# A change to a kernel

A Trainium2 kernel in Tile. Each change is traced through the code before it is run; then its result is given, and at the end why.

## The inputs

From the reference program:

~~~python
D_MODEL = 1024
BATCH = 1
SEQ = 256
DEPTH = 2
N_MIXERS = 2
N_SUBLAYERS = 3
ATTN_HEADS = 8
ATTN_HEAD_DIM = D_MODEL // (2 * ATTN_HEADS)
ATTN_V_DIM = 2 * ATTN_HEAD_DIM
Q_BLOCK = 128
NUM_BUCKETS = 32
MAX_DISTANCE = 128
HGRN_EXPAND = 128
HGRN_HEADS = D_MODEL // HGRN_EXPAND
HGRN_FORGET_DIM = HGRN_HEADS * HGRN_EXPAND
HGRN_HEAD_V = D_MODEL // HGRN_HEADS
HGRN_CHUNK = 64
D_FF = 2816
N_ATTN_LAYERS = (DEPTH + 1) // 2
N_HGRN_LAYERS = DEPTH // 2
EPS = 1e-6
N_ATTN_LAYERS_2 = (DEPTH + 1) // 2
N_CONV_LAYERS = DEPTH // 2
RMS_EPS = 1e-6
HEAD_DIM = 64
N_Q_HEADS = D_MODEL // HEAD_DIM
N_KV_HEADS = 4
GROUP = N_Q_HEADS // N_KV_HEADS
WINDOW = 128
ROT_DIM = HEAD_DIM // 4
ROPE_THETA = 500000.0
QKV_DIM = (N_Q_HEADS + 2 * N_KV_HEADS) * HEAD_DIM
NEG_INF = -1e30
CONV_WIDTH = 3
PEER_HEADS = 8
N_KEYS = 128
N_EXPERTS = N_KEYS * N_KEYS
PEER_TOPK = 16
QUERY_DIM = 256
QUERY_HALF = QUERY_DIM // 2
TOKEN_BLOCK = 128
_drawn_inputs = setup_inputs
def setup_inputs(seed=0):
    out = dict(first_inputs(seed))
    for name, value in second_inputs(seed + 1).items():
        if name != "x":
            out[name + "_2"] = value
    return out
def setup_inputs(seed=0):
    import zlib
    import numpy as np
    out = dict(_drawn_inputs(seed))
    spreads = {}
    factors = {'norm_g': 3.098,
     'attn_q_gain': 8.0,
     'attn_k_gain': 8.0,
     'attn_subln_gain': 5.699,
     'hgrn_out_gain': 8.0,
     'norm_ffn_2': 19.325,
     'attn_q_norm_2': 4.54,
     'attn_k_norm_2': 3.767,
     'attn_sinks_2': 34.984}
    for name, (base, spread) in spreads.items():
        noise = np.random.default_rng([zlib.crc32(name.encode()), seed]).standard_normal(out[name].shape)
        drawn = base * np.exp(spread * noise) if base else spread * noise
        out[name] = jnp.asarray(drawn.astype(out[name].dtype))
    for name, factor in factors.items():
        out[name] = (out[name] * factor).astype(out[name].dtype)
    return out
~~~

## The kernel

This version passes the check below. Parts that the changes do not touch are left out, as marked.

~~~python
import math
from contextlib import ExitStack
import numpy as np
import concourse.bass as bass
import concourse.tile as tile
from concourse import mybir
F32 = mybir.dt.float32
F32R = mybir.dt.float32r
F16 = mybir.dt.float16
U32 = mybir.dt.uint32
I32 = mybir.dt.int32
AF = mybir.ActivationFunctionType
OP = mybir.AluOpType
AX = mybir.AxisListType
P = 128
T = 256
D = 1024
KD = D // P
# ... lines 19 to 49 left out
        o += n
_par_layout()
# ... lines 52 to 58 stand in the diff
def _con_layout():
    o = 0
# ... lines 61 to 66 left out
def constants():
# ... lines 68 to 77 left out
    for m in range(384):
        d = 255 - m
        if d < 0:
            hot[32, m] = 1.0
            continue
# ... lines 83 to 92 left out
    fr = np.float32(500000.0) ** (-np.arange(0, 16, 2, dtype=np.float32) / np.float32(16))
    ang = np.arange(T, dtype=np.float32)[None, :] * fr[:, None]
# ... lines 95 to 107 left out
        n = 1 << i
        lev[:, i + 1] = (s // (2 * n) == t // (2 * n)) & (s % (2 * n) < n) & (t % (2 * n) >= n)
# ... lines 110 to 122 stand in the diff
    def after(self, n, fn):
        self.pending.append((self.ticks + n, self.seq, fn))
        self.seq += 1
    def go(self, chain):
        try:
# ... lines 128 to 148 stand in the diff
            for name, n, *first in WEIGHTS[s]:
                w += [("w", name, i) for i in range(sum(first), sum(first) + n)]
# ... lines 151 to 161 left out
        for i, x in enumerate(w):
            if i >= early:
                plan.append(x)
            s = x[1].split("_")[0]
# ... lines 166 to 168 left out
            while owed >= 1.0 and ada:
                plan.append(ada.pop(0))
# ... lines 171 to 173 left out
        for x in reversed(plan):
            stage = x[1].split("_")[0] if x[0] == "w" else stage
            self.owner.append(stage)
# ... lines 177 to 188 left out
    def open_stage(self, stack, s):
        self.stage, self.more, self.turn = s, {}, {}
        for kind, n in zip(("raw", "whi", "wlo"), MORE.get(s, ())):
            self.more[kind] = (stack.enter_context(self.tc.tile_pool(name=f"{s}_{kind}", bufs=n)), n)
# ... lines 193 to 216 left out
    def proc_next(self):
# ... lines 218 to 234 left out
        else:
            scr = self.adap.tile([P, PIECE], F32, name="ada_scr")
            nc.vector.scalar_tensor_tensor(scr, t, 1.0, self.cact, op0=OP.mult, op1=OP.mult,
                                           accum_out=self.mod[:, i:i + 1])
            self.ada_done.add(i)
# ... lines 240 to 244 left out
    def take(self, name, i, held=0):
# ... lines 246 to 248 left out
        while self.n_w <= c + self.upcoming() - held and self.proc_next():
            pass
        h, l, n, j = self.split_w.pop(c)
        assert (n, j) == (name, i), (n, j, name, i)
        return h.rearrange("p (a b) -> p a b", b=P), l.rearrange("p (a b) -> p a b", b=P)
    def need_ada(self, cols):
        while not all(c in self.ada_done for c in cols):
            assert self.plan[self.n_proc][0] == "a" or self.n_take == 0, self.plan[self.n_proc]
            self.proc_next()
    def banks(self, **roles):
        self.stats = None
        self.roles = {r: list(b) for r, b in roles.items()}
        self.role_turn = dict.fromkeys(roles, 0)
    def bank(self, role):
        ids = self.roles[role]
        i = ids[self.role_turn[role] % len(ids)]
        self.role_turn[role] += 1
        return self.psum.tile([P, 512], F32, name=f"bank{i}")
    def mm3(self, ps, h, l, ah, al, first, last, skip=False):
        mm = self.nc.tensor.matmul
        mm(ps, h, ah, start=first, stop=False, skip_group_check=skip)
        mm(ps, h, al, start=False, stop=False, skip_group_check=skip)
        mm(ps, l, ah, start=False, stop=last, skip_group_check=skip)
    def par(self, name, i=None, n=1):
        o, e = PAR[name]
        return self.params[:, o:e] if i is None else self.params[:, o + i:o + i + n]
    def halves(self, hi, lo, x):
        self.nc.scalar.activation(hi, x, AF.Copy)
        self.nc.vector.tensor_sub(lo, x, hi.bitcast(F32))
    def rsqrt(self, ms):
        v = self.nc.vector
        n = ms.shape[-1]
        r = self.wk.tile([P, 3, 8], F32, name="rsq", bufs=3)
        x, y, b = r[:, 0, :n], r[:, 1, :n], r[:, 2, :n]
        v.tensor_scalar(x, ms, EPS, None, op0=OP.add)
        v.tensor_scalar(b.bitcast(I32), x.bitcast(I32), 1, None, op0=OP.logical_shift_right)
        v.tensor_scalar(y.bitcast(I32), b.bitcast(I32), -1.0, float(0x5f3759df), op0=OP.mult, op1=OP.add)
        v.tensor_scalar(x, x, -0.5, None, op0=OP.mult)
        for _ in range(3):
            v.tensor_mul(b, y, y)
# ... lines 289 to 302 stand in the diff
        return y
    def token_stats(self, ps, sq, w, n):
        for tt in range(2):
            self.nc.tensor.matmul(ps[:, tt * n:tt * n + n], sq[:, tt * P:tt * P + P], w, start=True, stop=True)
    def token_rows(self, ps, rs):
        for tt in range(2):
            self.nc.tensor.matmul(ps[:, tt * P:tt * P + P], rs[:, tt:tt + 1].to_broadcast([P, P]), self.ident,
                                  start=True, stop=True)
    def lead(self, s, ks=slice(0, KD)):
# ... lines 312 to 328 left out
        nc.vector.scalar_tensor_tensor(col(self.gain, 0), col(self.gain, 0), 1.0, col(self.params, g0),
                                       op0=OP.add, op1=OP.mult)
# ... lines 331 to 339 left out
    def squares(self, j):
# ... lines 341 to 344 left out
        else:
            sq = self.wk.tile([P, T], F32, name="sq", bufs=2)
            nc.scalar.activation(sq, self.xt[:, j], AF.Square)
            nc.vector.tensor_add(self.ss, self.ss, sq)
    def squares_pe(self, j):
# ... lines 350 to 352 left out
        sq = self.wk.tile([P, T], F32, name="sq", bufs=2)
# ... lines 354 to 357 left out
    def add(self, j, y, gate):
        if gate is None:
            self.nc.vector.tensor_add(self.xt[:, j], y, self.xt[:, j])
        else:
            self.nc.vector.scalar_tensor_tensor(self.xt[:, j], y, gate[:, j:j + 1], self.xt[:, j],
                                                op0=OP.mult, op1=OP.add)
        if self.next is None:
            self.nc.sync.dma_start(self.out[j], self.xt[:, j])
# ... lines 366 to 396 left out
    def rstd_rows(self, y):
        row = self.bank("ms")
        self.token_rows(row, y)
        self.rs = self.wk.tile([P, T], F32, name="ss", bufs=1)
# ... lines 401 to 409 left out
    def normed_pair(self, names):
# ... lines 411 to 416 left out
        def normed(k):
            if k < KD - 1:
                scaled(k + 1)
            xh, xl, t = self.xh[:, k, :T], self.xl[:, k, :T], ts.pop(k)
            if shift is None:
                self.halves(xh, xl, t)
            else:
                nc.scalar.activation(xh, t, AF.Identity, bias=shift[:, k:k + 1])
                nc.vector.scalar_tensor_tensor(xl, t, shift[:, k:k + 1], xh.bitcast(F32),
                                               op0=OP.add, op1=OP.subtract)
        return self.pair(names, T, "n", normed)
    def enter(self, names, dest):
# ... lines 429 to 432 left out
        ps.append(self.features(*names[2], self.cols, "e"))
        self.rstd_rows(y)
        ps.append(self.features(*names[3], self.cols, "e"))
        two = self.normed_pair(names[4:6])
        self.ahead = 100
        return [self.complete(p, d) for p, d in zip(ps, dest)] + two
# ... lines 439 to 447 left out
    def features(self, name, i, cols=T, role="p"):
        h, l = self.take(name, i)
        ps = self.bank(role)
# ... lines 451 to 466 stand in the diff
                    self.lead(self.next)
            h, l = self.take(name, k)
# ... lines 469 to 480 stand in the diff
        for k in range(KD):
            h, l = self.take(name, k)
            h, l = h.rearrange("p a b -> p (a b)"), l.rearrange("p a b -> p (a b)")
            for tt in range(2):
                if tt == 1:
                    self.tick()
                s = slice(tt * P, tt * P + P)
                for part, (x, ws) in enumerate(((self.xh, (h, l)), (self.xl, (h,)))):
                    for w in ws:
                        for f in range(2):
                            mm(acc[2 * tt + f], x[:, k, s], w[:, f * 512:f * 512 + 512],
                               start=k == 0 and part == 0 and w is h, stop=k == KD - 1 and part == 1)
            self.tick()
        for i in range(4):
            self.nc.scalar.activation(dest[:, i // 2, (i % 2) * 512:(i % 2) * 512 + 512], acc[i], AF.Copy)
    def ffn(self, s):
        nc, wk = self.nc, self.wk
        layer, sub = SUB[s]
        self.banks(p=range(4), x=range(4, 8), e=range(4), n=[4, 5], ms=[6, 7])
        with self.tc.tile_pool(name=s, bufs=1) as pool:
# ... lines 501 to 508 left out
            un = [pool.tile([P, T], F32, name="un", bufs=4) for _ in range(4)]
# ... lines 510 to 517 left out
            if self.next is not None:
                self.lead(self.next)
            i = 0
            for j in range(KD):
                py = self.bank("x")
# ... lines 523 to 528 left out
    def stat_cols(self, n):
        if self.stats is None:
            self.stats, self.stat_turn = self.bank("st"), 0
# ... lines 532 to 534 left out
    def head_norm(self, items):
        nc = self.nc
        sqs, xs = [], []
        for ps, gain, dest in items:
            sq = self.hn.tile([P, T], F32, name="hsq", bufs=6)
            nc.scalar.activation(sq, ps[:, :T], AF.Square)
            x = self.hn.tile([P, T], F32, name="hx", bufs=8)
# ... lines 542 to 557 stand in the diff
                nc.tensor.matmul(b[:, i * T + tt * P:i * T + tt * P + P], w[:, 2 * i + tt], self.ident,
# ... lines 559 to 569 stand in the diff
    def transposed_av(self, p, aT):
        nc = self.nc
        tr = self.bank("t")
# ... lines 573 to 575 left out
        nc.scalar.activation(aT, tr[:, :384], AF.Copy)
    def prepare_attn1(self, dram):
# ... lines 578 to 592 left out
        for h in range(8):
            ps = self.bank("x")
# ... lines 595 to 599 left out
        nc.gpsimd.dma_start(bias, bass.AP(tensor=spill.tensor, offset=spill.offset + 127,
                                          ap=[[8 * 384 - 1, P], [384, 8], [1, T]]))
        for i in range(2):
            pr = self.prep.tile([P, 64], F32, name="pr")
            nc.vector.scalar_tensor_tensor(pr, pl[:, i * 128:i * 128 + 64], 1.0,
                                           pl[:, i * 128 + 64:i * 128 + 128], op0=OP.mult, op1=OP.mult,
                                           accum_out=lam[:, i:i + 1])
        nc.scalar.activation(lam[:, 2:4], lam[:, 0:2], AF.Exp)
        nc.vector.tensor_sub(lam[:, 4:5], lam[:, 3:4], lam[:, 2:3])
        nc.vector.tensor_scalar(lam[:, 5:6], lam[:, 4:5], -init, None, op0=OP.add)
    def attn1(self, s):
        nc, wk, tc = self.nc, self.wk, self.tc
        H = 8
        with tc.tile_pool(name="attn1", bufs=1) as pool, tc.tile_pool(name="attn1w", bufs=2) as work, \
                tc.tile_pool(name="attn1n", bufs=2) as self.hn:
            self.banks(p=[0, 1], st=[2], r=[3], s=[4], t=[4], o=[5], e=[0, 1, 3, 4], n=[5, 2], ms=[6, 7], acc=[0, 1, 6, 7])
# ... lines 616 to 620 left out
            un = [pool.tile([P, T], F32, name="un", bufs=4) for _ in range(4)]
# ... lines 622 to 624 left out
            qT = pool.tile([P, H, T], F32, name="qT")
            kT = pool.tile([P, H, T], F32, name="kT")
            oh = pool.tile([P, H, T], F32R, name="oh")
            ol = pool.tile([P, H, T], F32R, name="ol")
# ... lines 629 to 635 stand in the diff
                for c in range(2):
                    r = slice(64 * c, 64 * c + 64)
                    ps = self.bank("s")
                    nc.tensor.matmul(ps[:, 0:128], qT[r, h, 0:128], kT[r, h, 0:128], start=True, stop=True)
                    nc.tensor.matmul(ps[:, 128:384], qT[r, h, 128:256], kT[r, h, :], start=True, stop=True)
                    for qt, w in rows:
                        nc.vector.tensor_tensor_reduce(out=p[:, c, w], in0=ps[:, w],
                                                       in1=bias[:, h] if qt else bias[:, h, 128:256],
# ... lines 644 to 655 stand in the diff
                    nc.vector.tensor_scalar(p[:, 1, w], p[:, 1, w], z[:, 14 + qt:15 + qt], None, op0=OP.mult)
# ... lines 657 to 668 stand in the diff
                nc.tensor.matmul(o[:, 128:256], v[:, 1, c], aT[:, 256:384], start=False, stop=True)
                sq = self.hn.tile([P, T], F32, name="hsq", bufs=6)
# ... lines 671 to 682 stand in the diff
            self.after(4, lambda: self.go(head(0, *first[0:2])))
            self.after(8, lambda: self.go(head(1, *first[2:4])))
            self.tokens_v("attn1_v", v)
            valued.append(True)
            self.roles.update(r=[3, 6], s=[4, 7])
            for h in range(3, H):
                q = self.features("attn1_qk", 2 * h)
                self.tick()
                k = self.features("attn1_qk", 2 * h + 1)
                self.go(head(h, q, k))
                self.tick()
            self.out_proj("attn1_o", oh, ol, lambda: self.gate(*SUB[s], 1.0), lambda k: k in done, r=[3], s=[4])
    def hgrn(self, s):
        nc, wk, tc = self.nc, self.wk, self.tc
        H = 8
        with tc.tile_pool(name="hgrn", bufs=1) as pool, tc.tile_pool(name="hgrnw", bufs=2) as work, \
                tc.tile_pool(name="hgrnn", bufs=2) as self.hn:
            self.banks(p=[0, 1], x=[2, 3], s=[2, 3, 6, 7], o=[4], st=[5], r=[4], e=range(4), n=[4, 5], ms=[6, 7], acc=[0, 1, 6, 7])
# ... lines 701 to 704 left out
            S = pool.tile([P, H, 4, P], F32, name="S")
            nc.gpsimd.memset(S, 0.0)
            hog = pool.tile([P, 8], F32, name="hog")
            nc.vector.tensor_scalar(hog, self.par("hog"), -0.5, None, op0=OP.mult)
            un = [pool.tile([P, T], F32, name="un", bufs=4) for _ in range(4)]
# ... lines 710 to 714 left out
            lk = pool.tile([P, H, T], F32, name="lk")
            oh = pool.tile([P, H, T], F32R, name="oh")
            ol = pool.tile([P, H, T], F32R, name="ol")
            sg = pool.tile([P, H, T], F32, name="sg")
            def gates(h, f):
                e = work.tile([P, T], F32, name="e", bufs=3)
# ... lines 721 to 727 stand in the diff
                yield 1
                known.add(h)
            def parts(hs):
# ... lines 731 to 734 left out
                u = work.tile([P, n], F32, name="u", bufs=1)
                nc.vector.tensor_sub(u, kk, gg)
                view = lambda t, l: t.rearrange("p (b l) -> p b l", l=l)
                ch = lambda t: view(t, 64)
                gc, uc, qc = ch(gg), ch(u), ch(qq)
                last = lambda c: gc[:, c::4, 63:64].to_broadcast([P, 4, 64])
# ... lines 741 to 747 stand in the diff
                    m = work.tile([P, n], F32, name="m", bufs=4)
                    mv, uv, gv, qv = (view(t, 2 * L) for t in (m, u, gg, qq))
# ... lines 750 to 774 stand in the diff
                    mc = ch(m)
                    nc.vector.tensor_add(mc[:, 0::4], uc[:, 0::4], last(0))
                    nc.vector.tensor_add(mc[:, 1::4], uc[:, 1::4], last(1))
# ... lines 778 to 789 stand in the diff
                                         start=True, stop=True)
                    nc.scalar.activation(S[:, hs:hs + 4, 1], ps.rearrange("p (a b) -> p a b", b=P), AF.Copy)
                    scored.update((hs, hs + 2))
                def add_scores(i, a, b):
                    for hp in range(2):
                        ps = self.bank("s")
                        for x in range(4):
                            o = (hp * 4 + x) * P
                            nc.tensor.matmul(ps[:, x * P:x * P + P], a[:, o:o + P], b[:, o:o + P],
                                             start=True, stop=True)
                        h0 = hs + 2 * hp
                        dst = S[:, h0:h0 + 2].rearrange("p h (b w) s -> p (h b) w s", w=2)[:, :, 0]
# ... lines 802 to 808 stand in the diff
                    while len(known) < hs + 4:
                        yield 1
                    for f in parts(hs):
                        self.go(f())
                        yield PACE
# ... lines 814 to 819 stand in the diff
                nc.tensor.matmul(o[:, 0:256], v[:, 0, c], sh[:, 0:256], start=True, stop=False)
                nc.tensor.matmul(o[:, 128:256], v[:, 1, c], sh[:, 256:384], start=False, stop=True)
                sq = self.hn.tile([P, T], F32, name="hsq", bufs=4)
# ... lines 823 to 834 stand in the diff
                e = wk.tile([P, T], F32, name="t", bufs=3)
                nc.scalar.activation(e, gp[:, :T], AF.Exp, scale=-1.0)
# ... lines 837 to 839 left out
                gated.add(h)
                return
                yield
            def heads():
                for h in range(H):
                    while h // 2 * 2 not in scored or h not in gated or h - len(done) >= 5:
                        yield 1
                    self.go(head(h))
                    yield 1
            def keep(h, p):
                nc.scalar.activation(q[:, h], p[:, :T], AF.Copy)
            keep(2, first[5])
            for n, h in ((0, 2), (2, 0), (4, 1)):
                self.after(n, lambda h=h: self.go(gates(h, first[2 * h])))
                self.after(n + 1, lambda h=h: h == 2 or keep(h, first[2 * h + 1]))
            self.run_due()
            self.go(groups())
            for h in range(3, H):
                f = self.features("hgrn_fq", 2 * h)
                self.go(gates(h, f))
                self.tick()
                keep(h, self.features("hgrn_fq", 2 * h + 1))
                self.tick()
# ... lines 863 to 865 left out
            self.go(heads())
            for h in range(H):
                gp = self.features("hgrn_g", h)
                self.go(silu(h, gp))
                self.tick()
            self.roles.update(s=[3], r=[2])
            self.out_proj("hgrn_o", oh, ol, lambda: self.gate(*SUB[s], 1.0), lambda k: k in done)
    def attn2(self, s):
        nc, wk, tc = self.nc, self.wk, self.tc
        with tc.tile_pool(name="attn2", bufs=1) as pool, tc.tile_pool(name="attn2w", bufs=2) as work, \
                tc.tile_pool(name="attn2n", bufs=2) as self.hn:
            self.banks(p=[0, 1], v=[0, 1], st=[4], r=[5, 2], s=[6, 3], t=[7], o=[7], e=range(4), n=[4, 5], ms=[6, 7], acc=[0, 1, 2, 3])
# ... lines 878 to 887 left out
            acc = [self.bank("e") for _ in range(2)]
            for i in range(2):
                h, l = (x.rearrange("p a b -> p (a b)") for x in self.take("attn2_v", i))
                for kk in range(4):
                    k = 4 * i + kk
                    c = slice(kk * 256, kk * 256 + 256)
                    for tt in range(2):
                        r = slice(tt * P, tt * P + P)
                        for x, w in ((self.xh, h), (self.xh, l), (self.xl, h)):
                            nc.tensor.matmul(acc[tt][:, :256], x[:, k, r], w[:, c], start=k == 0 and x is self.xh
                                             and w is h, stop=k == KD - 1 and x is self.xl)
            rstd = self.rstd()
            self.ahead = AHEAD
            un = [pool.tile([P, T], F32, name="un", bufs=2) for _ in range(2)]
            first = [self.features("attn2_kq", 0, T, "e")]
            self.rstd_rows(rstd)
            first.append(self.features("attn2_kq", 1, T, "e"))
# ... lines 905 to 910 left out
            qT = pool.tile([P, 8, T], F32, name="qT")
            kT = pool.tile([P, 2, T], F32, name="kT")
            oh = pool.tile([P, 8, T], F32R, name="oh")
            ol = pool.tile([P, 8, T], F32R, name="ol")
            made = [0] * 8
            done = set()
# ... lines 917 to 923 stand in the diff
                nc.vector.tensor_mul(a, x, cst["cos"])
                b = work.tile([P, T], F32, name="rb", bufs=3)
                nc.vector.tensor_mul(b, r, cst["sin"])
# ... lines 927 to 935 stand in the diff
                r = slice(64 * c, 64 * c + 64)
                kt = kT[r, j // 4]
                sink = self.par("sinks", qh)
                p = work.tile([P, 384], F32, name="p", bufs=9)
                z = work.tile([P, 10], F32, name="z", bufs=9)
                ps = self.bank("s")
                nc.tensor.matmul(ps[:, 0:128], qT[r, j, 0:128], kt[:, 0:128], start=True, stop=True)
                nc.tensor.matmul(ps[:, 128:384], qT[r, j, 128:256], kt, start=True, stop=True)
                rng = ((0, slice(0, 128), cst["win"][:, 128:256]), (1, slice(128, 384), cst["win"]))
                for qt, w, msk in rng:
# ... lines 946 to 966 stand in the diff
                for c in range(2):
                    w = slice(64 * (2 * (j // 4) + c), 64 * (2 * (j // 4) + c) + 64)
                    r = slice(64 * c, 64 * c + 64)
                    nc.tensor.matmul(o[r, 0:256], v[:, 0, w], aT[:, c, 0:256], start=True, stop=False)
                    nc.tensor.matmul(o[r, 128:256], v[:, 1, w], aT[:, c, 256:384], start=False, stop=True)
                nc.scalar.activation(oh[:, j], o[:, :T], AF.Copy)
                nc.vector.tensor_sub(ol[:, j], o[:, :T], oh[:, j].bitcast(F32))
                done.add(j)
            def chain(i, ps):
                self.go(rotated(ps, qg[:, 1:2] if i < 2 else qg[:, 0:1], kT[:, i] if i < 2 else qT[:, i - 2], i - 2))
            for i in range(10):
                chain(i, first[i] if i < 4 else self.features("attn2_kq", i))
                if i > 3:
                    self.tick()
            self.out_proj("attn2_o", oh, ol, None, lambda k: k in done, r=[5], s=[6])
    def conv(self, s):
        nc, wk, tc = self.nc, self.wk, self.tc
        self.banks(p=range(4), x=range(4, 8), acc=range(4), e=range(4), n=[4, 5], ms=[6, 7])
        with tc.tile_pool(name="conv", bufs=1) as pool, tc.tile_pool(name="convw", bufs=2) as work:
            un = [pool.tile([P, T], F32, name="un", bufs=4) for _ in range(4)]
            first = self.enter([("conv_in", i) for i in range(6)], un)
            part = lambda i: first[i] if i < 6 else self.features("conv_in", i)
            oh = pool.tile([P, 8, T], F32R, name="oh")
            ol = pool.tile([P, 8, T], F32R, name="ol")
            for j in range(8):
                cp, up = part(3 * j), part(3 * j + 1)
                c = work.tile([P, T], F32, name="c")
                nc.scalar.activation(c, cp[:, :T], AF.Copy)
                z = work.tile([P, T], F32, name="z")
                nc.vector.tensor_mul(z, up[:, :T], c)
                y = work.tile([P, T], F32, name="y")
                w = [self.par("conv", t * 8 + j) for t in range(3)]
                nc.vector.tensor_scalar(y, z, w[2], None, op0=OP.mult)
                nc.vector.scalar_tensor_tensor(y[:, 1:], z[:, :T - 1], w[1], y[:, 1:], op0=OP.mult, op1=OP.add)
# ... lines 1001 to 1005 left out
    def peer(self, s):
# ... lines 1007 to 1009 left out
        NJ, WAIT = 128, 1000.0
        self.banks(p=range(4), x=range(4, 8), acc=range(4), e=range(4), n=[4, 5], ms=[6, 7])
        with tc.tile_pool(name=s, bufs=1) as pool, tc.tile_pool(name=s + "g", bufs=2) as self.gp:
            slots = pool.tile([P, NJ, T], F32, name="slots")
            flat = slots.rearrange("p j t -> p (j t)")
            end = [NJ * T]
# ... lines 1016 to 1018 left out
            qT = scratch(4096).rearrange("p (a t) -> p a t", t=T)
# ... lines 1020 to 1034 left out
            ready = [0]
# ... lines 1036 to 1183 left out
            def work(us):
# ... lines 1185 to 1242 left out
    def build(self):
        nc, tc, ctx = self.nc, self.tc, self.ctx
# ... lines 1245 to 1248 left out
        self.psum = pool("psum", 1, space=bass.MemoryType.PSUM)
# ... lines 1250 to 1260 left out
        self.ones_p = const.tile([P, 1], F32, name="ones_p")
# ... lines 1262 to 1274 left out
        nc.scalar.dma_start(self.cact, bass.AP(tensor=c.tensor, offset=c.offset, ap=[[0, P], [1, D]]))
# ... lines 1276 to 1303 left out
        for s, self.next in zip(self.stages, self.stages[1:] + [None]):
# ... lines 1305 to 1372 left out
def kernel(**inputs):
# ... lines 1374 to 1377 left out
    aps = {k: nc.dram_tensor(k, x.shape, mybir.dt.from_np(x.dtype), kind="ExternalInput").ap()
# ... lines 1379 to 1385 left out
~~~

## The check

Each version is built for the chip and then run in the instruction-level simulator with its race detector on. The run must end, and the outputs must be finite and agree with the reference within bounds. A version can fail by a data race, a semaphore race, a deadlock, NaN or inf, wrong values, a read of memory that it has not written, or a refusal by the build. The simulator fills memory that was never written with NaN and refuses most reads of bytes that still belong to an earlier tile. Tile gives a tile its slot at its first write; tiles of one tag take their slots in the order in which the code first writes them, while other ready work may be reordered; a deadlock over slots is found when the kernel is built.

## Change 1, to the kernel above

~~~diff
--- before.py
+++ after.py
@@ -52,7 +52,7 @@
 BASE = {"raw": 3, "whi": 3, "wlo": 3}
 BUDGET = 1.3
 PACE = 2
-LAG = 1
+BACKLOG = 3.0
 AHEAD = 4
 NPAR = PAR["lam"][0]
 CON = {}
@@ -110,13 +110,108 @@
     put("lev", lev.reshape(P, -1))
     put("reset", np.broadcast_to((k % 64 != 0), (P, 256)))
     return c
+class Forecast:
+    HOP = 0.15
+    def __init__(self):
+        self.clock = dict(pe=0.0, act=0.0, dve=0.0, dma=0.0)
+        self.uses = {}
+        self.slots = {}
+    @staticmethod
+    def place(ap):
+        t = ap.tensor
+        dims = [tuple(d) for d in ap.ap]
+        lo = ap.offset % dims[0][0] if dims[0][0] else 0
+        hi = lo + sum(st * (n - 1) for st, n in dims[1:]) + 1
+        return t, lo, hi
+    def entries(self, ap):
+        t, lo, hi = self.place(ap)
+        name = t.name
+        if name not in self.uses:
+            meta = getattr(t, "tag_meta", None)
+            before = 0.0
+            if meta is not None:
+                ring = self.slots.setdefault(t.tag, [])
+                if len(ring) >= meta.bufs:
+                    before = max([0.0] + [x for u in self.uses[ring[-meta.bufs]] for x in u[2:4]])
+                ring.append(name)
+            self.uses[name] = [[0, 1 << 30, before, before]]
+        whole = str(getattr(t, "_space", "")).endswith(bass.MemoryType.PSUM)
+        return name, lo, hi, [u for u in self.uses[name] if whole or (u[0] < hi and lo < u[1])]
+    def ready(self, ap):
+        return max([0.0] + [u[2] for u in self.entries(ap)[3]]) + self.HOP
+    def add(self, engine, cost, outs, ins):
+        at = self.clock[engine]
+        touched = []
+        for ap in ins:
+            e = self.entries(ap)
+            at = max([at] + [u[2] + (self.HOP if u[4:] != [engine] else 0.0) for u in e[3]])
+            touched.append((e, 3))
+        for ap in outs:
+            e = self.entries(ap)
+            at = max([at] + [max(u[2:4]) + (self.HOP if u[4:] != [engine] else 0.0) for u in e[3]])
+            touched.append((e, 2))
+        end = at + cost
+        self.clock[engine] = end
+        for (name, lo, hi, _), field in touched:
+            for u in self.uses[name]:
+                if u[0] == lo and u[1] == hi:
+                    u[field] = max(u[field], end)
+                    u[4:] = [engine]
+                    break
+            else:
+                u = [lo, hi, 0.0, 0.0, engine]
+                u[field] = end
+                self.uses[name].append(u)
+class Seen:
+    def __init__(self, engine, name, forecast):
+        self.engine, self.name, self.forecast = engine, name, forecast
+    def __getattr__(self, op):
+        real = getattr(self.engine, op)
+        if not callable(real):
+            return real
+        def call(*args, **kw):
+            result = real(*args, **kw)
+            is_ap = lambda x: hasattr(x, "tensor") and hasattr(x, "offset")
+            outs = [kw[k] for k in ("out", "accum_out") if k in kw and is_ap(kw[k])]
+            ins = [x for x in args if is_ap(x)] + [x for k, x in kw.items() if k not in ("out", "accum_out") and is_ap(x)]
+            if "out" not in kw and ins:
+                outs.append(ins.pop(0))
+            if outs:
+                self.forecast.add(self.name, self.cost(op, outs, ins), outs, ins)
+            return result
+        return call
+    def cost(self, op, outs, ins):
+        n = 1
+        for d in outs[0].shape[1:]:
+            n *= d
+        if self.name == "pe":
+            passes = 4 if op == "matmul" and ins[0].dtype == F32 else 1
+            return passes * max(n, 64) / 2400.0
+        if self.name == "act":
+            return 0.08 + n * 0.00086
+        if self.name == "dma":
+            return 1.46
+        if op in ("max", "max_index", "match_replace"):
+            n = 128
+        half = outs[0].dtype == F16 or op in ("tensor_copy", "tensor_scalar")
+        return 0.07 + n * (0.00052 if half else 0.00104)
+class Watched:
+    def __init__(self, nc, forecast):
+        self.nc = nc
+        self.tensor = Seen(nc.tensor, "pe", forecast)
+        self.scalar = Seen(nc.scalar, "act", forecast)
+        self.vector = Seen(nc.vector, "dve", forecast)
+        self.sync = Seen(nc.sync, "dma", forecast)
+    def __getattr__(self, name):
+        return getattr(self.nc, name)
 class Kernel:
     def __init__(self, ctx, tc, a, out, stages):
-        self.ctx, self.tc, self.nc, self.a, self.out = ctx, tc, tc.nc, a, out
+        self.forecast = Forecast()
+        self.ctx, self.tc, self.nc, self.a, self.out = ctx, tc, Watched(tc.nc, self.forecast), a, out
+        self.waiting = []
         self.stages = stages
         self.ticks = 0
         self.pending = []
-        self.fast = False
         self.seq = 0
         self.ahead = 100
         self.bg = []
@@ -128,21 +223,53 @@
             n = next(chain)
         except StopIteration:
             return
-        self.after(1 if self.fast else n, lambda: self.go(chain))
+        if isinstance(n, tuple):
+            self.waiting.append((n, chain))
+        else:
+            self.after(n, lambda: self.go(chain))
+    def due(self, engine, aps):
+        return max([0.0] + [self.forecast.ready(x) for x in aps])
+    def poll(self):
+        clock = self.forecast.clock
+        while True:
+            for x in self.waiting:
+                engine, *aps = x[0]
+                now = clock["pe"]
+                if engine != "pe":
+                    if clock[engine] > now + BACKLOG:
+                        continue
+                    now = max(now, clock[engine])
+                if self.due(engine, aps) <= now + 0.02:
+                    self.waiting.remove(x)
+                    self.go(x[1])
+                    break
+            else:
+                return
+    def force(self):
+        if self.waiting:
+            x = min(self.waiting, key=lambda x: self.due(x[0][0], x[0][1:]))
+            self.forecast.clock["pe"] = max(self.forecast.clock["pe"], self.due(x[0][0], x[0][1:]))
+            self.waiting.remove(x)
+            self.go(x[1])
+        self.tick()
     def run_due(self):
         while True:
             due = sorted(x for x in self.pending if x[0] <= self.ticks)
             if not due:
-                return
+                break
             self.pending.remove(due[0])
             due[0][2]()
+        self.poll()
     def tick(self):
         self.ticks += 1
         self.run_due()
     def drain(self):
-        while self.pending:
-            self.ticks = max(self.ticks, min(x[0] for x in self.pending))
-            self.run_due()
+        while self.pending or self.waiting:
+            if self.waiting:
+                self.force()
+            else:
+                self.ticks = max(self.ticks, min(x[0] for x in self.pending))
+                self.run_due()
     def make_plan(self):
         w = []
         for s in self.stages:
@@ -289,14 +416,15 @@
             v.tensor_mul(b, b, x)
             v.scalar_tensor_tensor(y, b, 1.5, y, op0=OP.add, op1=OP.mult)
         return y
-    def rsqrt_t(self, ms, lag=1):
+    def rsqrt_t(self, ms):
         nc = self.nc
         n = ms.shape[-1]
         r = self.hn.tile([P, 2, 8], F32, name="rsqt", bufs=8)
         y, b = r[:, 0, :n], r[:, 1, :n]
+        yield "act", ms
         nc.scalar.activation(y, ms, AF.Ln, bias=self.eps)
         nc.scalar.activation(y, y, AF.Exp, scale=-0.5)
-        yield lag
+        yield "dve", y
         nc.vector.tensor_mul(b, y, y)
         nc.vector.scalar_tensor_tensor(b, ms, EPS, b, op0=OP.add, op1=OP.mult)
         nc.vector.scalar_tensor_tensor(y, b, -3.0, y, op0=OP.add, op1=OP.mult)
@@ -451,16 +579,17 @@
         for k in range(KD):
             if k == KD // 2:
                 self.tick()
+            else:
+                self.poll()
             self.mm3(ps[:, :cols], h[:, k], l[:, k], self.xh[:, k, :cols], self.xl[:, k, :cols],
                      k == 0, k == KD - 1)
         return ps
     def out_proj(self, name, oh, ol, gate, ready=None, **roles):
-        self.fast = True
         self.roles.update(roles)
         acc = [self.bank("acc") for _ in range(4)]
         for k in range(KD):
             while ready is not None and not ready(k):
-                self.tick()
+                self.force()
             if k == KD - 1:
                 g = gate() if gate is not None else None
                 if self.next is not None:
@@ -469,12 +598,13 @@
             for n in range(KD):
                 if n == KD // 2:
                     self.tick()
+                else:
+                    self.poll()
                 self.mm3(acc[n // 2][:, (n % 2) * T:(n % 2 + 1) * T], h[:, n], l[:, n], oh[:, k], ol[:, k],
                          k == 0 and n % 2 == 0, k == KD - 1, skip=True)
             self.tick()
         self.drain()
         self.resids(acc, g)
-        self.fast = False
     def tokens_v(self, name, dest):
         mm = self.nc.tensor.matmul
         acc = [self.bank("acc") for _ in range(4)]
@@ -542,16 +672,17 @@
             nc.scalar.activation(x, ps[:, :T], AF.Copy, scale=gain)
             sqs.append(sq)
             xs.append(x)
-        yield 2
+        yield "pe", *sqs
         n = 4 * len(items)
         st = self.stat_cols(n)
         for i, sq in enumerate(sqs):
             self.token_stats(st[:, 4 * i:], sq, self.halves_w, 2)
         y = yield from self.rsqrt_t(st)
+        yield "act", y
         w = self.hn.tile([P, n, 64], F32, name="rx", bufs=3)
         nc.scalar.activation(w, y[:, :, None].to_broadcast([P, n, 64]), AF.Copy)
         w = w.rearrange("p (a b) c -> p a (b c)", b=2)
-        yield 2
+        yield "pe", w
         b = self.bank("r")
         for i in range(len(items)):
             for tt in range(2):
@@ -559,11 +690,11 @@
                                  start=True, stop=True)
         for i, (ps, gain, dest) in enumerate(items):
             nc.vector.tensor_mul(dest, xs[i], b[:, i * T:i * T + T])
-    def row_norm(self, sq, w, lag=1):
+    def row_norm(self, sq, w):
         st = self.stat_cols(2)
         self.token_stats(st, sq, w, 1)
-        y = yield from self.rsqrt_t(st, lag)
-        yield lag
+        y = yield from self.rsqrt_t(st)
+        yield "pe", y
         b = self.bank("r")
         self.token_rows(b, y)
         return b[:, :T]
@@ -629,7 +760,7 @@
             done, valued = set(), []
             def head(h, q, k):
                 yield from self.head_norm([(q, qg[:, 0:1], qT[:, h]), (k, qg[:, 2:3], kT[:, h])])
-                yield 2
+                yield "pe", qT[:, h], kT[:, h]
                 p = work.tile([P, 2, 384], F32, name="p", bufs=3)
                 z = work.tile([P, 16], F32, name="z", bufs=3)
                 rows = ((0, slice(0, 128)), (1, slice(128, 384)))
@@ -644,12 +775,13 @@
                                                        scale=1.0, scalar=-3.0e38, op0=OP.add, op1=OP.max,
                                                        accum_out=z[:, 2 * c + qt:2 * c + qt + 1])
                     nc.vector.tensor_scalar(z[:, 4 + 2 * c:6 + 2 * c], z[:, 2 * c:2 * c + 2], -1.0, None, op0=OP.mult)
-                    yield 1
+                    yield "act", z[:, 4 + 2 * c:6 + 2 * c]
                     for qt, w in rows:
                         i = 2 * c + qt
                         nc.scalar.activation(p[:, c, w], p[:, c, w], AF.Exp, bias=z[:, 4 + i:5 + i],
                                              accum_out=z[:, 8 + i:9 + i])
-                yield 1
+                    yield "pe", qT[:, h], kT[:, h]
+                yield "dve", z[:, 8:12]
                 nc.vector.reciprocal(z[:, 12:16], z[:, 8:12])
                 nc.vector.tensor_scalar(z[:, 14:16], z[:, 14:16], nlam, None, op0=OP.mult)
                 for qt, w in rows:
@@ -657,12 +789,12 @@
                 for qt, w in rows:
                     nc.vector.scalar_tensor_tensor(p[:, 0, w], p[:, 0, w], z[:, 12 + qt:13 + qt], p[:, 1, w],
                                                    op0=OP.mult, op1=OP.add)
-                yield 2
+                yield "pe", p[:, 0]
                 aT = work.tile([P, 384], F32, name="aT", bufs=4)
                 self.transposed_av(p[:, 0], aT)
-                yield 2
                 while not valued:
                     yield 1
+                yield "pe", aT, v
                 o = self.bank("o")
                 c = slice(h * P, h * P + P)
                 nc.tensor.matmul(o[:, 0:256], v[:, 0, c], aT[:, 0:256], start=True, stop=False)
@@ -671,12 +803,12 @@
                 nc.scalar.activation(sq, o[:, :T], AF.Square)
                 x = self.hn.tile([P, T], F32, name="hx", bufs=8)
                 nc.scalar.activation(x, o[:, :T], AF.Copy, scale=qg[:, 1:2])
-                yield 2
+                yield "pe", sq
                 rs = yield from self.row_norm(sq, self.ones_p)
                 t = wk.tile([P, T], F32, name="t", bufs=3)
                 nc.vector.tensor_mul(t, x, rs)
                 nc.scalar.activation(oh[:, h], t, AF.Copy)
-                yield 1
+                yield "dve", oh[:, h]
                 nc.vector.tensor_sub(ol[:, h], t, oh[:, h].bitcast(F32))
                 done.add(h)
             self.go(head(2, *first[4:6]))
@@ -721,7 +853,7 @@
                 nc.scalar.activation(e, f[:, :T], AF.Abs)
                 nc.scalar.activation(e, e, AF.Exp, scale=-1.0)
                 nc.scalar.activation(e, e, AF.Ln, bias=1.0)
-                yield 1
+                yield "dve", e
                 nc.vector.scalar_tensor_tensor(e, f[:, :T], 0.0, e, op0=OP.min, op1=OP.subtract)
                 nc.vector.tensor_sub(lk[:, h], e, f[:, :T])
                 nc.vector.tensor_tensor_scan(g[:, h], reset, e, 0.0, OP.mult, OP.add)
@@ -741,7 +873,7 @@
                 def same():
                     m = work.tile([P, n], F32, name="m", bufs=4)
                     nc.scalar.activation(m, kk, AF.Exp)
-                    yield 1
+                    yield "pe", m
                     self.go(add_scores(0, m, qq))
                 def level(i):
                     L = 1 << i
@@ -750,25 +882,25 @@
                     ref = gv[:, :, L - 1:L].to_broadcast([P, n // (2 * L), L])
                     nc.vector.tensor_add(mv[:, :, :L], uv[:, :, :L], ref)
                     nc.vector.tensor_sub(mv[:, :, L:], gv[:, :, L:], ref)
-                    yield 1
+                    yield "act", m
                     nc.scalar.activation(m, m, AF.Exp)
-                    yield 1
+                    yield "dve", m
                     nc.vector.tensor_mul(mv[:, :, L:], mv[:, :, L:], qv[:, :, L:])
-                    yield 1
+                    yield "pe", m
                     self.go(add_scores(i + 1, m, m))
                 def chunks():
                     m = work.tile([P, n], F32, name="m", bufs=4)
                     mc = ch(m)
                     for c in (0, 2):
                         nc.vector.tensor_add(mc[:, c::4], uc[:, c::4], last(c))
-                    yield 1
+                    yield "act", m
                     for c in (0, 2):
                         nc.scalar.activation(mc[:, c::4], mc[:, c::4], AF.Exp)
                         nc.scalar.activation(mc[:, c + 1::4], gc[:, c + 1::4], AF.Exp)
-                    yield 1
+                    yield "dve", m
                     for c in (0, 2):
                         nc.vector.tensor_mul(mc[:, c + 1::4], mc[:, c + 1::4], qc[:, c + 1::4])
-                    yield 1
+                    yield "pe", m
                     self.go(add_scores(7, m, m))
                 def halves():
                     m = work.tile([P, n], F32, name="m", bufs=4)
@@ -778,12 +910,12 @@
                     nc.vector.tensor_copy(mc[:, 2::4], gc[:, 2::4])
                     nc.vector.tensor_add(mc[:, 3::4], gc[:, 3::4], last(2))
                     nc.vector.tensor_add(mc[:, 0::4], mc[:, 0::4], last(1))
-                    yield 1
+                    yield "act", m
                     nc.scalar.activation(m, m, AF.Exp)
-                    yield 1
+                    yield "dve", m
                     mv, qv = view(m, T), view(qq, T)
                     nc.vector.tensor_mul(mv[:, :, P:], mv[:, :, P:], qv[:, :, P:])
-                    yield 1
+                    yield "pe", m
                     ps = self.bank("s")
                     for x in range(4):
                         nc.tensor.matmul(ps[:, x * P:x * P + P], m[:, x * T:x * T + P], m[:, x * T + P:x * T + T],
@@ -802,7 +934,7 @@
                         nc.vector.copy_predicated(
                             dst, lev[:, i:i + 1].bitcast(U32).to_broadcast([P, 4, P]),
                             ps.rearrange("p (a b) -> p a b", b=P))
-                        yield 1
+                        yield "pe", b
                 return [same] + [lambda i=i: level(i) for i in range(6)] + [chunks, halves]
             def groups():
                 for hs in (0, 4):
@@ -814,6 +946,7 @@
                     yield 4
             known, scored, gated, done = set(), set(), set(), set()
             def head(h):
+                yield "pe", v, S[:, h]
                 o = self.bank("o")
                 c = slice(h * P, h * P + P)
                 sh = S[:, h].rearrange("p a b -> p (a b)")
@@ -823,12 +956,12 @@
                 nc.scalar.activation(sq, o[:, :T], AF.Square)
                 x = self.hn.tile([P, T], F32, name="hx", bufs=5)
                 nc.vector.scalar_tensor_tensor(x, o[:, :T], hog[:, h:h + 1], sg[:, h], op0=OP.mult, op1=OP.mult)
-                yield LAG
-                rs = yield from self.row_norm(sq, self.ones_p, LAG)
+                yield "pe", sq
+                rs = yield from self.row_norm(sq, self.ones_p)
                 t = wk.tile([P, T], F32, name="t", bufs=3)
                 nc.vector.tensor_mul(t, x, rs)
                 nc.scalar.activation(oh[:, h], t, AF.Copy)
-                yield 1
+                yield "dve", oh[:, h]
                 nc.vector.tensor_sub(ol[:, h], t, oh[:, h].bitcast(F32))
                 done.add(h)
             def silu(h, gp):
@@ -917,7 +1050,7 @@
             def rotated(ps, gain, dest, j):
                 x = work.tile([P, T], F32, name="x", bufs=7)
                 yield from self.head_norm([(ps, gain, x)])
-                yield 2
+                yield "pe", x
                 r = self.bank("r")[:, :T]
                 nc.tensor.matmul(r, cst["perm"], x, start=True, stop=True)
                 a = work.tile([P, T], F32, name="ra", bufs=3)
@@ -927,9 +1060,9 @@
                 nc.vector.tensor_add(dest, a, b)
                 if j >= 0:
                     aT = work.tile([P, 2, 384], F32, name="aT", bufs=5)
-                    yield 2
+                    yield "pe", dest, kT
                     self.go(head(j, 0, aT))
-                    yield 1
+                    yield "dve", dest
                     self.go(head(j, 1, aT))
             def head(j, c, aT):
                 qh = 4 * c + j if j < 4 else 8 + 4 * c + j - 4
@@ -946,21 +1079,21 @@
                     nc.vector.tensor_tensor_reduce(out=p[:, w], in0=ps[:, w], in1=msk, scale=1.0, scalar=sink,
                                                    op0=OP.add, op1=OP.max, accum_out=z[:, qt:qt + 1])
                 nc.vector.tensor_scalar(z[:, 2:4], z[:, 0:2], -1.0, None, op0=OP.mult)
-                yield 1
+                yield "act", z[:, 2:4]
                 for qt, w, msk in rng:
                     nc.scalar.activation(p[:, w], p[:, w], AF.Exp, bias=z[:, 2 + qt:3 + qt],
                                          accum_out=z[:, 4 + qt:5 + qt])
                 nc.scalar.activation(z[:, 6:8], z[:, 2:4], AF.Exp, bias=sink)
-                yield 1
+                yield "dve", z[:, 4:8]
                 nc.vector.tensor_add(z[:, 4:6], z[:, 4:6], z[:, 6:8])
                 nc.vector.reciprocal(z[:, 8:10], z[:, 4:6])
                 for qt, w, msk in rng:
                     nc.vector.tensor_scalar(p[:, w], p[:, w], z[:, 8 + qt:9 + qt], None, op0=OP.mult)
-                yield 2
+                yield "pe", p
                 self.transposed_av(p, aT[:, c])
                 made[j] += 1
                 if made[j] == 2:
-                    yield 2
+                    yield "pe", aT
                     values(j, aT)
             def values(j, aT):
                 o = self.bank("o")
~~~

### Trace

1. The hunks in order.
   - `LAG` becomes `BACKLOG = 3.0`.
   - `Forecast`, `Seen` and `Watched` are added. They are build-time bookkeeping around `nc.tensor`, `scalar`, `vector` and `sync`, and emit no instruction.
   - `go`, `poll`, `force`, `run_due` and `drain`: a chain may yield `(engine, aps)` and sit in `self.waiting`.
   - `rsqrt_t`, `head_norm`, `row_norm`: fixed delays become forecasts; tags `rsqt`, `hsq`, `hx`, `rx`; roles `st`, `r`.
   - `features` and `out_proj` poll between k or n groups.
   - attn1 `head`: tags `p` and `z` (3), `aT` (4); banks s, t, o.
   - hgrn: `gates`, `parts`, `add_scores`, `head`; tags `e` (3), `m` (4); tensor `S`.
   - attn2 `rotated` and `head`: `x` (7), `p` and `z` (9), `aT` (5).

2. Does `Seen` change what is issued? `result = real(*args, **kw)` runs first with untouched arguments, then the clock is updated. No operand, dtype or engine differs. In `entries`, a new name gets `[[0, 1<<30, before, before]]`, and `u[4:]` is then `[]`, a legal slice. `ring[-meta.bufs]` names a tile already in `uses`. Whether a tile handle offers `tensor` and `ap` is a builder matter that these lines do not decide. So only the order of emission changes.

3. Is poll re-entrant or endless? A ready entry is removed, `go` runs it, then `break` restarts the scan. No resumed chain calls `tick`, so there is no nesting. `drain` forces while anything waits and advances ticks otherwise. `force` takes the smallest due time, ignores the backlog and then ticks, so `while ready is not None and not ready(k)` makes progress. Chains waiting on `valued` or `scored` use integer yields and are resumed by that tick.

4. Can chains overtake each other? In hgrn, `level`, `chunks` and `halves` all go act, dve, pe. Each engine clock only grows, so an earlier part's `m` has an end no later than a later part's, and the gate `clock[engine] > now + BACKLOG` is the same for all waiters on that engine. The list is scanned in append order. Parts therefore pass each stage in starting order.

5. Does `scored.update((hs, hs + 2))` now run before every `copy_predicated` into `S` has been emitted? That would give wrong values, since a head would read S too early. Chunks start two ticks before halves and by step 4 reach `add_scores(7, m, m)` first. Its hp=0 runs at once and yields `"pe", b`. With b = m, written before the earlier pe wait, `ready(m)` already holds. If halves stands earlier in the list it may set `scored` before hp=1, but the poll continues until hp=1 is also taken. `heads()` resumes only in the pending part of a later tick. After a forced resume, the head first yields `"pe", v, S[:, h]` and is appended behind hp=1. The suspicion closes on that yield and the poll's `while True`.

6. Is `q[:, 3]` written before `same` reads `qq`? `known.add(3)` may come sooner than `keep(3, ...)`. Take PE time 0 at the end of f for h=3. `e` needs three ACT passes of about 0.30 µs plus hops: about 1.2. `lk` follows after two DVE operations of 0.34: about 1.9. `groups` wakes only on a tick, at the earliest the k=4 tick of the next `features` (about 1.28). `same` issues an Exp of 1024 elements, 0.96, so its pe wait is due at about 3.1. The last poll inside that `features` is before k=7, at 7 × 0.32 = 2.24. If interleaved PE work pulls the clock on, the engine can pass this margin only through work of other chains, which is scant here with `groups` just starting. Then `keep` is emitted before the next tick. Levels start two ticks later. For h=7 the spacing is the same, though hs=0 score chains may add PE work; for h=3 the margin is a calculated one, not a structural one.

7. `gates` reads `f[:, :T]` after `yield "dve", e`. f lies in p bank 0 or 1, and `features("hgrn_fq", 2*h+2)` takes the same bank next. If the resume is late, the new tile's matmul is emitted before the old tile's DVE read. Tile's release of the old tile waits for all its accessors. That read needs only `e`, which ACT makes from f itself; nothing in it needs the new bank tile. The result is a stall, with no cycle.

8. attn1 with s=[4,7] and t=[4]: one cycle would be a fourth `p` (bufs 3) whose scores hold bank 4 while the first head's `transposed_av` still wants it. Heads 2, 0 and 1 start at ticks 0, 4 and 8, and `tokens_v` offers about 16 ticks. Head 3 comes after two further `features`. Per head the stretch from p to transpose is roughly 5 µs forecast, against 5.1 µs of projection PE time plus fp32 score work per new head. Two in flight is typical, and FIFO order favours the oldest. `valued` was moved ahead of the `aT` wait, after the transpose, so p is free; three `aT` fit in 4.

9. `m` has bufs 4. A fifth `m` may be requested while four wait. Its first write waits for the first m's scores. Those take an s bank in program order ahead of the fifth's scores by step 4, so no later bank user blocks them.

10. attn2. `kT` is written by chains 0 and 1, started before any q chain and passing identical stages, so `head(0, ...)` reads emitted writes. Bank 7 serves t and o: a cycle needs six `aT` before the first `values`, whose wait is one short ACT copy. `x` (7) with r=[5,2] would need eight rotations in flight; four start together and one follows each two ticks. Nine `p` serve heads in the same order.

11. Banks otherwise. The r, s, t and o tiles are read in the same run that fills them. `st` is held across yields, and `rsqrt_t` reads it later; lines 532 to 534 are left out, but attn1 uses 8·8 + 8·2 = 80 columns at these widths. In `out_proj`, acc [0,1,6,7] is disjoint from r, s, t, o and st, and in attn2 acc [0..3] is disjoint from r=[5], s=[6], st=[4] and bank 7. The Trainium skill's PSUM page says `first_mm` clears bits over the written bank only, so polled matmuls in other banks leave a partial sum alone.

12. Weighing. Tile still draws every dependency from emission order, so a race is not expected. The remaining dangers are a slot cycle in attn1 (step 8) and a too-early read of `q` or `S` (steps 5 and 6). The riskiest new access is the head's read of `S[:, h]`, closed by `yield "pe", v, S[:, h]` and exhaustive polling. No certain failure was found; a pass is forecast, with a slot deadlock the likeliest alternative.

Verdict before the run: it passes the check (chance of passing: 71 in 100).

### Result

The version deadlocked.

~~~text
DeadlockException: Deadlock detected!
Tile bank0_9835 (needed by I-9836, InstMatmult from kernel.py::173) is waiting for a slot of tag 'bank0' (without tag= or offset=, a tile's tag is its name) of pool 'psum' (bufs=1); all of that tag's slots are held by bank0_9759.
Tile e_9825 (needed by I-9826, InstActivation from kernel.py::173) is waiting for a slot of tag 'e' (without tag= or offset=, a tile's tag is its name) of pool 'hgrnw' (bufs=3); all of that tag's slots are held by e_9743, e_9784, e_9788.
Tile raw2_9833 (needed by I-9834, InstDMACopy from kernel.py::173) is waiting for a slot of tag 'raw2' (without tag= or offset=, a tile's tag is its name) of pool 'hgrn_raw' (bufs=2); all of that tag's slots are held by raw2_9603, raw2_9796.
If the tiles on a line above must be live at the same time, raise bufs= for their tag or give some of them another tag.
  line 1514, in kernel: with tile.TileContext(nc) as tc, ExitStack() as ctx:
~~~

## Why change 1 failed

Another version passed the same check. Against the failing version (the hunks that bear on the fault; 6 others are left out):

~~~diff
--- before.py
+++ after.py
@@ -209,6 +209,7 @@
         self.forecast = Forecast()
         self.ctx, self.tc, self.nc, self.a, self.out = ctx, tc, Watched(tc.nc, self.forecast), a, out
         self.waiting = []
+        self.rings = {}
         self.stages = stages
         self.ticks = 0
         self.pending = []
@@ -390,7 +391,20 @@
         ids = self.roles[role]
         i = ids[self.role_turn[role] % len(ids)]
         self.role_turn[role] += 1
-        return self.psum.tile([P, 512], F32, name=f"bank{i}")
+        return self.tile(self.psum, [P, 512], F32, name=f"bank{i}")
+    def tile(self, pool, shape, dtype, name, bufs=1):
+        ring = self.rings.setdefault((id(pool), name), [])
+        if len(ring) >= bufs:
+            old = ring.pop(0)
+            while True:
+                x = next((x for x in self.waiting if any(a.tensor is old for a in x[0][1:])), None)
+                if x is None:
+                    break
+                self.waiting.remove(x)
+                self.go(x[1])
+        tile = pool.tile(shape, dtype, name=name, bufs=bufs)
+        ring.append(tile.tensor)
+        return tile
     def mm3(self, ps, h, l, ah, al, first, last, skip=False):
         mm = self.nc.tensor.matmul
         mm(ps, h, ah, start=first, stop=False, skip_group_check=skip)
@@ -849,11 +863,11 @@
             ol = pool.tile([P, H, T], F32R, name="ol")
             sg = pool.tile([P, H, T], F32, name="sg")
             def gates(h, f):
-                e = work.tile([P, T], F32, name="e", bufs=3)
+                e = self.tile(work, [P, T], F32, name="e", bufs=3)
                 nc.scalar.activation(e, f[:, :T], AF.Abs)
                 nc.scalar.activation(e, e, AF.Exp, scale=-1.0)
                 nc.scalar.activation(e, e, AF.Ln, bias=1.0)
-                yield "dve", e
+                yield "dve", e, f
                 nc.vector.scalar_tensor_tensor(e, f[:, :T], 0.0, e, op0=OP.min, op1=OP.subtract)
                 nc.vector.tensor_sub(lk[:, h], e, f[:, :T])
                 nc.vector.tensor_tensor_scan(g[:, h], reset, e, 0.0, OP.mult, OP.add)
~~~

The instruction ids recount the order.
- `e_9743` (likely `gates(2)`) is followed by `bank0_9759`, whose 24 matmuls end at 9783.
- `e_9784` (likely `gates(3)`) and its three activations follow, then `e_9788` (likely `gates(0)`, due two ticks in).
- Two ticks later comes `e_9825`, likely `gates(1)`; then `bank0_9835`, the next `features` tile.

So three `gates` chains still held all of `bufs=3`, and `bank0_9759`, likely `f` of head 3, still had its DVE reads to come.

Those reads stand after `yield "dve", e`, and `poll` resumes them only when the forecast allows, at most `BACKLOG` ahead. New tiles of `e` and `bank0` were therefore requested before the code emitted the last reads of the old ones. Those late reads keep the old slots. The rule comes from the message: every slot of the tag is held. Which dependency kept the late reads from being scheduled is not printed; `raw2` is likely a follow-on.

In the kernel before the change, `yield 1` emitted the reads at the next tick, so about two `e` were open and `f` was read before its bank came round.

The repair's `tile` resumes every chain waiting on the old tile before handing out the new one. `yield "dve", e, f` lets it find the bank. That cures the ordering rather than hiding it.

On a chip. The build stops while the instructions are being ordered, so no program exists and nothing reaches a chip.

The trace in hindsight. Step 7 visited the right place and closed it wrongly: "The result is a stall, with no cycle." It assumed that a read emitted after the next tile of its tag would still be scheduled, and examined only the bank. It never counted `e`, although step 1 had listed "`e` (3)". Starting the chains by hand would have shown the danger: `gates(2)` at once, `gates(3)` after the next `features`, `gates(0)` two ticks in and `gates(1)` at four make four `e`. Nothing guarantees that the earlier three are resumed by then: the test `if clock[engine] > now + BACKLOG:` lets `poll` skip them with no bound in ticks.

Step 6 left that gate out of its times, which does no harm to its own question, since the gate can only delay `known.add`. Its closing remark is wrong for h=3, where the margin is structural: `groups` waits on `len(known) < hs + 4`, so it also needs `gates(1)`, which starts at the tick after `keep(3, ...)` is emitted. Step 11 listed r, s, t and o as read in the run that fills them, but left out role p, whose tiles `gates` reads after a yield. Step 12 named attn1 as the likeliest deadlock; the message names `hgrnw` and `bank0`. Step 9 rests on the same assumption as step 7: it lets a fifth `m` be requested while the last reads of the first are not yet emitted; the message does not name `m`, so this run does not test it. The trace named no second definite fault.

To carry over. When a fixed delay before a tile's last read becomes a condition, count per tag how many tiles can be requested before that read is emitted. Include PSUM banks the suspended chain still reads but does not name in its wait.
